# A change to a kernel

A Trainium2 kernel in raw Bass. Each change is traced through the code before it is run; then its result is given, and at the end why.

## The inputs

From the reference program:

~~~python
D_MODEL = 1024
BATCH = 1
SEQ = 1024
DEPTH = 1
DEC_BATCH = 8
DEC_SEQ = 4
PAST_LEN = 256
PAGE_SIZE = 128
MIX_WIDTH = D_MODEL
ATTN_WIDTH = MIX_WIDTH // 2
REC_WIDTH = MIX_WIDTH - ATTN_WIDTH
A_HEADS = 4
A_HD = ATTN_WIDTH // (2 * A_HEADS)
A_VD = 2 * A_HD
R_HEADS = 4
R_DK = REC_WIDTH // R_HEADS
R_DV = REC_WIDTH // R_HEADS
REC_CHUNK = 64
N_BUCKETS = 32
MAX_DISTANCE = 128
D_FF = ((8 * D_MODEL // 3 + 127) // 128) * 128
CONV_W = 3
Q_BLOCK = 128
EPS = 1e-6
IN_COLS = 3 * ATTN_WIDTH + 4 * REC_WIDTH
SPLITS = [ATTN_WIDTH, 2 * ATTN_WIDTH, 3 * ATTN_WIDTH,
          3 * ATTN_WIDTH + REC_WIDTH, 3 * ATTN_WIDTH + 2 * REC_WIDTH, 3 * ATTN_WIDTH + 3 * REC_WIDTH]
kernel_name = 'hymba_diffattn_hgrn2_convglu_step'
_drawn_inputs = setup_inputs
def setup_inputs(seed: int = 0) -> dict:
    key = jax.random.key(seed)
    ks = jax.random.split(key, 24)
    n_pages = PAST_LEN // PAGE_SIZE
    used = DEC_BATCH * n_pages
    n_phys = used + max(1, used // 4)
    nrm = lambda k, s, sc: jax.random.normal(k, s, jnp.float32) * sc
    page_table = jax.random.permutation(ks[0], n_phys)[:used].reshape(DEC_BATCH, n_pages).astype(jnp.int32)
    return {
        'x_prompt': nrm(ks[1], (BATCH, SEQ, D_MODEL), 1.0),
        'x_sample': nrm(ks[2], (DEC_BATCH, DEC_SEQ, D_MODEL), 1.0),
        'cache_k': nrm(ks[3], (DEPTH, n_phys, PAGE_SIZE, A_HEADS, 2, A_HD), 1.0),
        'cache_v': nrm(ks[4], (DEPTH, n_phys, PAGE_SIZE, A_HEADS, A_VD), 1.0),
        'page_table': page_table,
        'state_hgrn': nrm(ks[5], (DEPTH, DEC_BATCH, R_HEADS, R_DK, R_DV), 0.3),
        'state_conv': nrm(ks[6], (DEPTH, DEC_BATCH, CONV_W - 1, D_FF), 1.0),
        'rel_bias': nrm(ks[7], (N_BUCKETS, A_HEADS), 0.5),
        'norm1_g': 1.0 + nrm(ks[8], (DEPTH, D_MODEL), 0.02),
        'w_in': nrm(ks[9], (DEPTH, D_MODEL, IN_COLS), D_MODEL ** -0.5),
        'qk_norm_g': 1.0 + nrm(ks[10], (DEPTH, 2, 2, A_HD), 0.02),
        'lambda_qk': nrm(ks[11], (DEPTH, 4, A_HD), 0.1),
        'subln_g': 1.0 + nrm(ks[12], (DEPTH, A_VD), 0.02),
        'hgrn_lb': nrm(ks[13], (DEPTH + 1, REC_WIDTH), 0.1),
        'hgrn_onorm_g': 1.0 + nrm(ks[14], (DEPTH, R_DV), 0.02),
        'w_out': nrm(ks[15], (DEPTH, MIX_WIDTH, D_MODEL), MIX_WIDTH ** -0.5),
        'norm2_g': 1.0 + nrm(ks[16], (DEPTH, D_MODEL), 0.02),
        'w_gate': nrm(ks[17], (DEPTH, D_MODEL, D_FF), D_MODEL ** -0.5),
        'w_up': nrm(ks[18], (DEPTH, D_MODEL, D_FF), D_MODEL ** -0.5),
        'conv_w': nrm(ks[19], (DEPTH, CONV_W, D_FF), CONV_W ** -0.5),
        'conv_b': nrm(ks[20], (DEPTH, D_FF), 0.01),
        'w_down': nrm(ks[21], (DEPTH, D_FF, D_MODEL), D_FF ** -0.5),
    }
def setup_inputs(seed=0):
    import zlib
    import numpy as np
    out = dict(_drawn_inputs(seed))
    spreads = {}
    factors = {'qk_norm_g': 2.815,
     'subln_g': 5.941,
     'hgrn_onorm_g': 7.491,
     'norm2_g': 2.835,
     'conv_b': 8.0}
    for name, (base, spread) in spreads.items():
        noise = np.random.default_rng([zlib.crc32(name.encode()), seed]).standard_normal(out[name].shape)
        drawn = base * np.exp(spread * noise) if base else spread * noise
        out[name] = __import__('jax').numpy.asarray(drawn.astype(out[name].dtype))
    for name, factor in factors.items():
        out[name] = (out[name] * factor).astype(out[name].dtype)
    return out
~~~

## The kernel

This version passes the check below. Parts that the changes do not touch are left out, as marked.

~~~python
import math
from contextlib import ExitStack
import numpy as np
import concourse.bass as bass
from concourse import mybir
F32 = mybir.dt.float32
F32R = mybir.dt.float32r
I32 = mybir.dt.int32
ALU = mybir.AluOpType
ACT = mybir.ActivationFunctionType
AX = mybir.AxisListType
P = 128
D = 1024
KC = D // P
T = 1024
NB = 8
TS = 4
NS = NB * TS
TT = T + NS
NT = T // P
NPC = 3
PW = TT // NPC
H = 4
HD = 64
FW = H * P
PARTS = 7
FF = 2816
FC = FF // P
PAST = 256
# ... lines 30 to 35 left out
BW = 3 * P
NK = PAST + NS
# ... lines 38 to 44 stand in the diff
def piece(n):
    return slice(n * PW, (n + 1) * PW)
class Chain:
    def __init__(self, sem):
        self.sem, self.n = sem, 0
# ... lines 50 to 78 left out
    def sem(name):
        sems.append(nc.alloc_semaphore(name))
        return sems[-1]
# ... lines 82 to 84 left out
        nc.clear_and_free_semaphores(keep["last"])
    keep["last"], keep["sems"] = keep["sems"], []
# ... lines 87 to 96 left out
        last = nc.tensor.matmul(out, wlo[:, k, :], hi[:, k, :], start=False, stop=(k == chunks - 1))
    return last
Q_POS, K_POS, V_POS, F_POS, G_POS, RQ_POS, RI_POS = range(PARTS)
# ... lines 100 to 103 left out
HH_AT = ROOM
HL_AT = HH_AT + KC * TT
# ... lines 106 to 111 left out
L_USE = {0: 0, 1: 2, 2: 3, 3: 7, 4: 8, 5: 9, 6: 11, 7: 12}
SG_USE, U_USE, SO_USE, SU_USE, SA_USE, O_USE, SR_USE = 4, 5, 10, 13, 15, 17, 19
# ... lines 114 to 121 left out
def chunk_of(h, pos):
    return h * PARTS + pos
# ... lines 124 to 128 left out
def slot_of(ck):
    return 2 if ck == 2 else ck % 2
def weights_landed(ck):
    return 16 if ck == 2 else 16 * (ck // 2 + (1 if ck % 2 or ck < 2 else 0))
X_AT = [0, 1024, 2048, 3168, 4192, 5472, 7584, 8608, 9632]
# ... lines 134 to 149 stand in the diff
def level_tokens(l):
    return TT if l < SLEVELS else T
def trunk(nc, io, keep, room, at):
    with ExitStack() as ctx:
        sb, ps, sem = open_memory(nc, ctx, keep["sems"])
# ... lines 155 to 158 left out
        Q, K, ZV = part(0, TT), part(1056, TT), part(2112, TT)
        KTOK, V = tiles(3168, NT + 1), tiles(4320, NT + 1)
# ... lines 161 to 164 left out
        OA = part(15168, T)
        OR = part(16192, TT)
        ST = tiles(17248, NT + 1)
        SIN = tiles(18400, NB)
        E = part(19424, 2 * T).rearrange("p (m t) -> p m t", m=2)
# ... lines 170 to 176 left out
        hf = part(HF_AT, TT).rearrange("p (s w) -> p s w", s=NPC)
        SQK, LNK = part(SQK_AT, TT), part(LNK_AT, TT)
        skew = part(SKEW_AT, H * BW).rearrange("p (h w) -> p h w", h=H)
        lq = part(LQ_AT, 4 * HD).rearrange("p (a c) -> p a c", a=4)
        vrows = room[0:NVEC, VROWS_AT:VROWS_AT + P]
        lprod = part(LPROD_AT, 2 * HD).rearrange("p (a c) -> p a c", a=2)
        relrow = room[0:33, RELROW_AT:RELROW_AT + H * P].rearrange("p (h c) -> p h c", h=H)
        dist = room[0:33, DIST_AT:DIST_AT + BW]
        rel = sb("rel", [33, H])
# ... lines 186 to 190 left out
        smask = sb("smask", [P, 2, NS])
        xT = part(17632, KC * TT).rearrange("p (k t) -> p k t", k=KC)
        hh = at("h_hi", [P, KC, TT], HH_AT, F32R)
        hl = at("h_lo", [P, KC, TT], HL_AT, F32R)
# ... lines 195 to 202 stand in the diff
        KT = [at(f"s_KT{j}", [P, H, PAST], HH_AT + 4096 + 1024 * j) for j in range(4)]
        V_ROOM = [at(f"s_V{j}", [P, 2, FW], HH_AT + 8192 + 1024 * j) for j in range(4)] + kp
        QZ = at("s_QZ", [P, NB, H, 32], HH_AT + 12288)
        OV = at("s_OV", [P, 2, FW], HH_AT + 13312)
# ... lines 207 to 219 left out
        rx = sb("rx", [P, NT + 1])
# ... lines 221 to 229 left out
        zp = [ps(f"z_ps{b}", [P, 512]) for b in range(2)]
        S = ps("S", [P, 2, T])
        TA = ps("TA", [P, 512])
        TB = ps("TB", [P, 512])
        ms = [S[:, 0, 0:512], S[:, 1, 0:512]]
        rec = [S[:, 0, 512:T], S[:, 1, 512:T]]
        trs = zp
# ... lines 237 to 249 stand in the diff
        raw_in = [sem(f"raw_in{s}") for s in range(3)]
        whi_ready = sem("whi_ready")
        w_ready = sem("w_ready")
        z_ready = sem("z_ready")
        z_free = sem("z_free")
# ... lines 255 to 308 left out
        with nc.Block() as block:
            @block.sync
            def _(sp):
                def load(ck):
                    h, pos = divmod(ck, PARTS)
                    sp.dma_start(raw[slot_of(ck)][:, :, :], w_view[:, COLUMNS[pos], :, h, :]).then_inc(raw_in[slot_of(ck)], 16)
                def tokens(t):
                    src, rows = x_tile(io, t)
                    sp.dma_start(x[t][0:rows, :], src).then_inc(x_in[X_GROUP[t]], 16)
                def store_x(b):
                    cols = slice(BATCH * P * b, min(BATCH * P * (b + 1), TT))
# ... lines 320 to 337 left out
                    sp.wait_ge(or_normed, h + 1)
                    sp.dma_start(io["o_d"][H + h], OR).then_inc(or_stored, 16)
# ... lines 340 to 349 stand in the diff
                sp.dma_start(lq, io["lambda_qk"].broadcast_to([P, 4, HD])).then_inc(keep["late_in"], 16)
                sp.dma_start(pt[:, :], io["page_table"].rearrange("(o b) n -> o (b n)", o=1)).then_inc(table_in, 16)
                store_x(0)
                for ck in (3, 4):
                    sp.wait_ge(w_ready, ck - 1)
                    load(ck)
                store_x(1)
                sp.wait_ge(skew_ready, H)
# ... lines 358 to 363 stand in the diff
                    sp.dma_start(keep["bias"][:, h, :], shifted[:, 0:2 * P]).then_inc(keep["skewed"], 16)
                for ck in range(NCK):
                    h, pos = divmod(ck, PARTS)
                    if 2 < ck < NCK - 2:
                        sp.wait_ge(w_ready, ck + 1)
# ... lines 369 to 432 left out
            def _(pool):
                tt = nc.gpsimd.tensor_tensor
                def low(ck):
# ... lines 436 to 445 stand in the diff
                    mid = bl[:, :, 0, w - 1:w].broadcast_to([P, n // (2 * w), w])
                    tt(xl[:, :, 0, :], mid, bl[:, :, 0, :], ALU.subtract)
                    tt(xl[:, :, 1, :], bl[:, :, 1, :], mid, ALU.subtract).then_inc(d_ready, 1)
                def gated(h):
                    pool.wait_ge(gate_ready, h + 1)
                    tt(RG, RG, S2, ALU.mult).then_inc(rg_ready, 1)
# ... lines 452 to 458 left out
                def recurrence(h):
# ... lines 460 to 474 left out
                    if more:
                        low(chunk_of(h + 1, V_POS))
                    for l in (5, 6, 7):
                        u = L_USE[l - 4]
                        pool.wait_ge(rec_ready[u % 2], rec_use(h, u))
# ... lines 480 to 489 stand in the diff
                    if h == H - 1:
                        pool.wait_ge(z_ready, NPC * NCK)
                        nc.gpsimd.memset(QZ[:, :, :, :], 0.0).then_inc(qz_clear, 1)
                    recurrence(h)
                for d in range(2):
                    pool.wait_ge(mhi_ready, d + 1)
                    tt(m_lo[d][:, :, :], m_raw[:, d, :, :], m_hi[d][:, :, :].bitcast(F32), ALU.subtract).then_inc(mlo_ready, 1)
            @block.tensor
            def _(pe):
                mm = nc.tensor.matmul
                ident = keep["ident"]
                def unit(h, pos, n):
                    ck, k = chunk_of(h, pos), unit_of(h, pos, n)
                    if n == 0:
                        pe.wait_ge(w_ready, ck + 1)
                    pe.wait_ge(z_free, k - 1)
                    split_product(nc, zp[k % 2][:, 0:PW], whi[ck % 2], wlo[ck % 2], hh[:, :, piece(n)], hl[:, :, piece(n)]).then_inc(z_ready, 1)
                def sums(h, i, n):
                    j = sums_of(h, i, n)
# ... lines 509 to 514 stand in the diff
                        pe.wait_ge(qk_ln, j - 1)
                    src = SQK if (h, i) == (0, 1) else S1
                    mm(ms[j % 2][:, 0:PW], keep["blk"][:, :], src[:, piece(n)], start=True, stop=True).then_inc(qk_ms, 1)
                def to_tiles(bank, src, first, end):
                    for t in range(first, end):
                        rows = P if t < NT else NS
                        last = nc.tensor.transpose(bank[0:rows, (t - first) * P:(t - first + 1) * P], src[:, t * P:t * P + rows], ident[:, :])
                    return last
                def in_a(h, name, src, first, end):
                    if ta_use(h, name) > 1:
                        pe.wait_ge(ta_free, ta_use(h, name) - 1)
                    to_tiles(TA, src, first, end).then_inc(ta_ready, 1)
# ... lines 527 to 824 left out
                def turn_tokens(t, half):
                    rows, bank = P if t < NT else NS, (TA, TB)[half]
                    pe.wait_ge(x_in[X_GROUP[t]], X_LANDED[X_GROUP[t]])
                    if t:
                        pe.wait_ge(x_ev[half], t)
                    for j in range(4):
                        last = nc.tensor.transpose(bank[:, j * P:j * P + rows], x[t][0:rows, (half * 4 + j) * P:(half * 4 + j + 1) * P], ident[0:rows, 0:rows])
                    last.then_inc(x_tr[half], 1)
                def token_scales(b):
                    pe.wait_ge(rx_ready, b + 1)
                    if b:
                        pe.wait_ge(rb_ready, b)
                    for t in range(BATCH * b, BATCH * (b + 1)):
                        rows, at_col = P if t < NT else NS, (t - BATCH * b) * P
                        last = mm(xms[:, at_col:at_col + rows], rx[0:rows, t:t + 1].broadcast_to([rows, P]), ident[0:rows, 0:rows], start=True, stop=True)
                    last.then_inc(ms_ready, 1)
                def bias_rows(h):
                    if h >= 2:
# ... lines 843 to 850 stand in the diff
                    ck = "QKV".index(part)
                    u, whole = NPC * n + ck, piece(n)
                    if n == 0 and k == 0:
                        pe.wait_ge(w_ready, ck + 1)
# ... lines 855 to 862 stand in the diff
                    last = mm(out, wlo[ck][:, k, :], hh[:, k, whole], start=False, stop=(k == KC - 1))
                    if k == KC - 1:
                        last.then_inc(z_ready, 1)
                def first_units(n, steps):
                    for step in steps:
                        kind, rest = step[0], step[1:]
                        if kind in "QKV":
                            chunk(n, kind, int(rest))
                        elif kind == "T":
                            for half in ("a", "b") if len(rest) == 1 else (rest[1],):
                                turn_tokens(int(rest[0]), "ab".index(half))
# ... lines 874 to 890 stand in the diff
                first_units(2, UNITS_2)
# ... lines 892 to 897 left out
            def _(act):
                a = nc.scalar.activation
                link = keep["act_chain"].of(act)
                def high(ck):
                    s = slot_of(ck)
                    act.wait_ge(raw_in[s], weights_landed(ck))
                    if ck in (3, 4):
                        act.wait_ge(z_ready, unit_of(0, 4 - ck, NPC - 1) + 1)
                    elif ck > 4:
                        act.wait_ge(z_ready, NPC * (ck - 1))
                    a(whi[s][:, :, :], raw[s][:, :, :], ACT.Copy).then_inc(whi_ready, 1)
                def bank_of(k):
                    return first_z[k % NPC] if k < FIRST else zp[k % 2]
                def evict(h, pos, n, dst):
                    k = unit_of(h, pos, n)
                    act.wait_ge(z_ready, k + 1)
                    return a(dst[:, piece(n)], bank_of(k)[:, 0:PW], ACT.Copy)
                def squared(h, i, n, dst):
                    k = unit_of(h, i, n)
                    evict(h, i, n, dst)
                    if i and h:
                        act.wait_ge(qk_ms, 2 * NPC * h + n + 1)
                    squares = SQK if (h, i) == (0, 1) else S1
                    a(squares[:, piece(n)], bank_of(k)[:, 0:PW], ACT.Square).then_inc(z_free, 1)
# ... lines 922 to 1110 left out
                def token_squares(t):
                    rows = P if t < NT else NS
                    act.wait_ge(x_in[X_GROUP[t]], X_LANDED[X_GROUP[t]])
                    if t == 2 * BATCH:
                        act.wait_ge(x_tr[1], BATCH + 1)
# ... lines 1116 to 1177 stand in the diff
                squared(0, 1, 2, K)
                log(0, 0, 2)
# ... lines 1180 to 1184 left out
                evict(0, V_POS, 2, ZV).then_inc(z_free, 1)
# ... lines 1186 to 1191 left out
            def _(dve):
                v = nc.vector
                link = keep["dve_chain"].of(dve)
                def scale(h, i, z):
# ... lines 1196 to 1198 left out
                def from_a(h, name, dst, first, end):
                    rows = P if first < NT else NS
# ... lines 1201 to 1415 left out
                    link(v.tensor_tensor(sc[:, g, :], Sg[g][:, 0:NK], keep["sbias"][:, g, :], ALU.add))
# ... lines 1417 to 1482 left out
                def tokens_turned(t, half):
                    rows, bank = P if t < NT else NS, (TA, TB)[half]
# ... lines 1485 to 1493 stand in the diff
                    v.tensor_copy(rb0[:, cols], xms[:, 0:cols.stop - cols.start]).then_inc(rb_ready, 1)
                    dve.wait_ge(rb_ready, b + 1)
                def normed(n, k):
                    j = n * KC + k
                    if k == 0:
# ... lines 1499 to 1567 stand in the diff
                link(v.tensor_scalar(gsub, gsub, 1.0 - LAM_INIT, None, ALU.mult))
                scale(0, 0, Q)
                link(v.tensor_tensor(lsum[:, 0:1], lexp[:, 0:1], lexp[:, 1:2], ALU.subtract))
                link(v.tensor_scalar(keep["lam"][:, 0:1], lsum[:, 0:1], LAM_INIT, None, ALU.add))
# ... lines 1572 to 1585 left out
LAST = [("piece", 0), ("piece", 1), ("tile", 0), ("tile", 1), ("piece", 2)] + [("tile", t) for t in range(2, NT + 1)]
# ... lines 1587 to 1593 left out
def tail(nc, io, keep, room, at):
    with ExitStack() as ctx:
        sb, ps, sem = open_memory(nc, ctx, keep["sems"])
        names = ("g0", "u0", "g1", "u1", "d0", "d1")
        whi = {n: keep["m_hi"][k] for k, n in enumerate(names)}
        wlo = {n: keep["m_lo"][k] for k, n in enumerate(names)}
# ... lines 1600 to 1603 left out
        hh = at("f_hi", [P, KC, TT], HH_AT, F32R)
        hl = at("f_lo", [P, KC, TT], HL_AT, F32R)
        OA, OR = room[:, OA_AT:OA_AT + T], room[:, OR_AT:OR_AT + TT]
        acc = room[:, ACC_AT:ACC_AT + KC * TT].rearrange("p (k t) -> p k t", k=KC)
        OS, total, raw, o_first = keep["OS"], keep["total"], keep["m_raw"], keep["o_first"]
# ... lines 1609 to 1612 left out
        hf = gate[:, 0:TT].rearrange("p (s w) -> p s w", s=NPC)
# ... lines 1614 to 1624 left out
        x_back = keep["x_in"][1:1 + NPC]
# ... lines 1626 to 1630 left out
        o_in = keep["o_in"]
        osq_ready, oms_ready, orb_ready, on_ready = sem("osq_ready"), sem("oms_ready"), sem("orb_ready"), sem("osn_ready")
# ... lines 1633 to 1640 stand in the diff
        gs_ready = sem("gs_ready")
        u_ready, u_free = sem("u_ready"), sem("u_free")
# ... lines 1643 to 1669 left out
        with nc.Block() as block:
# ... lines 1671 to 1847 left out
            def _(act):
                a = nc.scalar.activation
                def high(d):
                    if d >= 6:
                        act.wait_ge(low_ready, 12)
                    act.wait_ge(raw_in[d % 3], 16 * (d // 3 + 1))
                    a(ohi[d], raw[:, d % 3, :, :], ACT.Copy).then_inc(mhi_ready, 1)
# ... lines 1855 to 1869 left out
                def part_source(n, k):
                    w = T - n * PW if n == NPC - 1 and k < H else PW
                    cols = slice(n * PW, n * PW + w)
# ... lines 1873 to 1877 left out
                def part_high(i):
                    n, k = O_SPLITS[i]
                    src, cols = part_source(n, k)
                    if k in (H - 1, 2 * H - 1):
                        if k == 2 * H - 1:
                            act.wait_ge(orn_ready, n + 1)
                    else:
# ... lines 1885 to 1891 stand in the diff
                    a(total[:, piece(n)], gp[n][:, 0:PW], ACT.Ln, bias=keep["eps"][:, 0:1], scale=1.0 / P).then_inc(sln_ready, 1)
                act.wait_ge(oms_ready, 1)
                a(rs[:, 1, :, :], oms[:, 0:H * NS].rearrange("p (h t) -> p h t", h=H), ACT.Ln, bias=keep["eps"][:, 0:1], scale=1.0 / P).then_inc(orb_ready, 1)
                act.wait_ge(sln_ready, NPC)
                for n in range(NPC):
# ... lines 1897 to 1904 stand in the diff
                        if n == 0:
                            if d + 3 < KC:
                                high(d + 3)
                            part_high(KC + 2 * d), part_high(KC + 2 * d + 1)
                        square(n, d)
                        if n == 1 and d == 0:
                            act.wait_ge(on_ready, 1)
                            a(hh[:, 0:H, new], OS[:, :, :], ACT.Copy).then_inc(ohi_ready, 1)
# ... lines 1913 to 1962 left out
                for t in range(NT + 1):
# ... lines 1964 to 1970 left out
                    a(ybuf[t % 5][0:w, 4 * P:8 * P], yp[t % 2][1][0:w, :], ACT.Copy).then_inc(y_free[1], 1)
                    act.wait_ge(y_free[0], turned_before + t + 1)
                    act.wait_ge(y_free[1], turned_before + t + 1)
# ... lines 1974 to 1979 left out
            def _(dve):
                v = nc.vector
                link = keep["dve_chain"].of(dve)
# ... lines 1983 to 1989 stand in the diff
                    j = n * KC + d
# ... lines 1991 to 1993 left out
                    else:
                        dve.wait_ge(total_ready, j)
                        v.tensor_tensor(total[:, piece(n)], total[:, piece(n)], sq[j % 2], ALU.add).then_inc(total_ready, 1)
                def scale(n, k):
                    j = n * KC + k
                    if k == 0:
                        dve.wait_ge(rb_ready, NPC + n + 1)
# ... lines 2001 to 2004 left out
                def split_low(n, k):
                    j = n * KC + k
                    dve.wait_ge(hi_ready, before + j + 1)
                    v.tensor_tensor(hl[:, k, piece(n)], hf[:, j % NPC, :], hh[:, k, piece(n)].bitcast(F32), ALU.subtract).then_inc(lo_ready, 1)
                def part_low(i):
                    n, k = O_SPLITS[i]
                    w = T - n * PW if n == NPC - 1 and k < H else PW
                    cols = slice(n * PW, n * PW + w)
                    if k == H - 1:
                        src = OA[:, cols]
                    elif k == 2 * H - 1:
                        src = OR[:, cols]
                    else:
# ... lines 2018 to 2037 stand in the diff
                            sum_up(n, d)
                        if n == 1 and d == 1:
                            dve.wait_ge(ohi_ready, 1)
                            v.tensor_tensor(hl[:, 0:H, new], OS[:, :, :], hh[:, 0:H, new].bitcast(F32), ALU.subtract).then_inc(olo_ready, 1)
# ... lines 2042 to 2055 left out
                def group(g, first, link):
                    def w(j, c):
                        return keep["vec"][:, bass.ds(g * G2 + (VECTORS["conv_w"][0] + j * FC + c), 1)]
                    def convolve(c):
                        bias = keep["vec"][:, bass.ds(g * G2 + (VECTORS["conv_b"][0] + c), 1)]
# ... lines 2061 to 2079 left out
                    def low(c):
                        dve.wait_ge(ah_ready, g * 2 + (c + 1))
                        v.tensor_tensor(alo[c][:, :], prod, ahi[c][:, :].bitcast(F32), ALU.subtract).then_inc(al_ready, 1)
# ... lines 2083 to 2123 left out
    half = np.arange(P) // HD
# ... lines 2125 to 2157 left out
def program(nc, arrays):
    io = {}
    for name, a in arrays.items():
        io[name] = nc.dram_tensor(name, a.shape, mybir.dt.from_np(a.dtype), kind="ExternalInput").ap()
    for name, shape in OUTPUTS:
        io[name] = nc.dram_tensor(name, shape, F32, kind="ExternalOutput").ap()
    for name, shape in SCRATCH:
        io[name] = nc.dram_tensor(name, shape, F32, kind="Internal").ap()
    with ExitStack() as ctx:
        sb = open_memory(nc, ctx, [])[0]
        keep = {n: sb(n, shape, dt) for n, shape, dt in (
# ... lines 2169 to 2171 left out
            ("vec", [P, NVEC], F32), ("QS", [P, H, NS], F32), ("KN", [P, H, NS], F32), ("OS", [P, H, NS], F32))}
        keep["bias"] = keep["bias_room"][:, 0:H * 2 * P].rearrange("p (h c) -> p h c", h=H)
        keep["sems"], keep["last"] = [], []
# ... lines 2175 to 2183 stand in the diff
        keep["skewed"] = ctx.enter_context(nc.semaphore("skewed"))
# ... lines 2185 to 2188 left out
        def at(name, shape, first, dt=F32):
            return nc.alloc_sbuf_tensor_at(name, shape, dt, offset=base + 4 * first)
# ... lines 2191 to 2207 left out
~~~

## The check

Each version is built for the chip and then run in the instruction-level simulator with its race detector on. The run must end, and the outputs must be finite and agree with the reference within bounds. A version can fail by a data race, a semaphore race, a deadlock, NaN or inf, wrong values, a read of memory that it has not written, or a refusal by the build. The simulator fills memory that was never written with NaN and refuses most reads of bytes that still belong to an earlier tile. The race detector takes semaphore waits and drains, with what follows from them, as order. Queue order serves between TensorE's matmuls and transposes, except in the row-tile case below; on another engine it does not order a compute instruction's write after an earlier compute instruction's read, whatever the distance. It also counts as data races, when nothing orders them, two engines on one PSUM bank and 32-partition quadrant, reads included; two matmuls from different row tiles of one tiling mode into one bank and quadrant; and two Pool instructions in which different Q7 cores both read or both write the same 16 partitions, the cores being counted from each operand's start partition. A wait on an engine's compute instruction covers its earlier compute instructions. Most reads of SBUF or PSUM bytes last written under another tensor's name are refused, padding included.

## Change 1, to the kernel above

~~~diff
--- before.py
+++ after.py
@@ -38,7 +38,7 @@
 VECTORS = {"norm1_g": (0, KC), "norm2_g": (8, KC), "conv_w": (16, 3 * FC), "conv_b": (82, FC), "qk_norm_g": (104, 2),
            "subln_g": (106, 1), "hgrn_onorm_g": (107, 1), "hgrn_lb": (108, 2 * H)}
 NVEC = 116
-TABLES = 15
+TABLES = 7
 def vector(keep, name):
     first, rows = VECTORS[name]
     return keep["vec"][:, first:first + rows]
@@ -134,16 +134,11 @@
 RB_AT, HF_AT, W2_AT, SKEW_AT, LQ_AT = 10656, 11712, 12768, 15840, 17376
 VROWS_AT, LPROD_AT, RELROW_AT, DIST_AT = 5216, 5344, 6528, 7040
 SQK_AT, LNK_AT, OLD_SQ_AT = 4192, 7584, 3168
-X_GROUP = [0, 1, 2, 3, 4, 5, 6, 6, 6]
-X_LANDED = [32, 16, 16, 16, 16, 16, 48]
+X_GROUP = [0, 1, 2, 3, 3, 3, 4, 4, 4]
+X_LANDED = [32, 16, 16, 48, 48]
 BATCH = 3
-LOW_ON_POOL = [n * KC + k for n in range(NPC) for k in range(KC) if n or k > 4]
-def lows(pool, j):
-    return len([i for i in range(j + 1) if (i in LOW_ON_POOL) == pool])
-UNITS_0 = ["Q0", "T3", "Q1", "Q2", "K0", "Q3", "K1", "T4a", "K2", "Q4", "V0", "T4b", "K3", "V1", "Q5", "V2", "T5a", "K4", "V3", "Q6", "T5b",
-           "K5", "V4", "Q7", "K6", "V5", "R1", "K7", "V6", "V7", "B2", "B3"]
-UNITS_1 = ["Q0", "Q1", "Q2", "K0", "T6", "Q3", "K1", "T7a", "Q4", "K2", "V0", "T7b", "Q5", "K3", "V1", "T8a", "Q6", "K4", "V2", "T8b", "Q7",
-           "R2", "K5", "V3", "K6", "V4", "K7", "V5", "V6", "V7", "Sq0", "Sk0"]
+UNITS_0 = ["T3", "Q0", "Q1", "T4", "Q2", "Q3", "T5", "Q4", "Q5", "Q6", "Q7", "R1"] +           ["K0", "K1", "T6a", "K2", "K3", "T6b", "B0", "B1", "K4", "K5", "T7a", "K6", "K7", "B2", "V0", "V1", "T7b", "V2", "V3", "T8a", "V4", "V5", "T8b", "V6", "V7", "B3"]
+UNITS_1 = [f"Q{k}" for k in range(KC)] + ["R2"] + [f"K{k}" for k in range(KC)] + ["E0"] + [f"V{k}" for k in range(KC)] + ["Sq0", "Sk0"]
 UNITS_2 = [f"Q{k}" for k in range(KC)] + ["Sq1", "Sk1"] + [f"K{k}" for k in range(KC)] + ["Sq2"] + [f"V{k}" for k in range(4)] + ["Sk2"] + [f"V{k}" for k in range(4, KC)]
 def blocks_of(x, w, n):
     return x[:, 0:n].rearrange("p (b s w) -> p b s w", s=2, w=w // 2)
@@ -195,8 +190,8 @@
         raw = [at(f"w_raw{s}", [P, KC, P], W2_AT if s == 2 else W_AT + s * D) for s in range(3)]
         whi = [at(f"w_hi{s}", [P, KC, P], W2_AT + D if s == 2 else W_AT + (2 + s) * D, F32R) for s in range(3)]
         wlo = [at(f"w_lo{s}", [P, KC, P], W2_AT + 2 * D if s == 2 else W_AT + (4 + s) * D, F32R) for s in range(3)]
-        sdist = [at(f"sdist{t}", [33, NK], HL_AT + (t // 2) * TT + PW + (t % 2) * NK) for t in range(TS)]
-        selrow = at("selrow", [33, TS, P], HL_AT + 2 * TT + PW)
+        selrow = keep["bias_room"][0:33, 0:TS * P].rearrange("p (t c) -> p t c", t=TS)
+        sdist = [keep["bias_room"][0:33, TS * P:TS * P + NK]] + [z[0:33, 2 * PW:2 * PW + NK] for z in (Q, K, ZV)]
         early_sq = at("early_sq", [P, D], HL_AT + 3 * TT + PW, mybir.dt.bfloat16)
         late_sq = part(OLD_SQ_AT, D)
         kp = [at(f"s_kp{j}", [P, 2, FW], HH_AT + 1024 * j) for j in range(4)]
@@ -237,13 +232,14 @@
         Sg = [S[:, 0, 0:512], S[:, 1, 0:512]]
         xms = S[:, 1, 0:512]
         first_z = zp + [S[:, 1, 512:T]]
-        pvec, psb = S[:, 1, 512:512 + NVEC], zp[1][:, 0:NK]
+        pvec, psb = S[:, 1, 512:512 + NVEC], S[:, 0, 0:NK]
         pb = [S[:, 0, 512 * (h % 2):512 * (h % 2) + BW] for h in range(H)]
         x_in = keep["x_in"]
         x_tr, x_ev = keep["turned"], keep["evicted"]
         rb_ready, hf_ready, hi_ready, lo_ready = keep["rb_ready"], keep["hf_ready"], keep["hi_ready"], keep["lo_ready"]
+        vec_in = sem("vec_in")
         tables_in, rel_ready, tab_ready, skew_ready = sem("tables_in"), sem("rel_ready"), sem("tab_ready"), sem("skew_ready")
-        std_ready = sem("std_ready")
+        std_ready, sbias_ready = sem("std_ready"), sem("sbias_ready")
         ms_ready = sem("ms_ready")
         rx_ready = sem("rx_ready")
         x_stored = sem("x_stored")
@@ -340,10 +336,19 @@
                 sp.dma_start(keep["ident"][:, :], io["c_ident"]).then_inc(x_in[0], 16)
                 for t in range(BATCH):
                     tokens(t)
-                for ck in range(3):
-                    load(ck)
-                for t in range(BATCH, NT + 1):
+                load(0)
+                for t in range(BATCH, 2 * BATCH):
                     tokens(t)
+                load(1), load(2)
+                for t in range(2 * BATCH, NT + 1):
+                    tokens(t)
+                sp.wait_ge(std_ready, 1)
+                sp.wait_ge(x_ev[1], BATCH)
+                sp.dma_start(rel[0:32, :], io["rel_bias"]).then_inc(tables_in, 16)
+                sp.dma_start(dist, io["c_dist"]).then_inc(tables_in, 16)
+                for t in range(TS):
+                    sp.dma_start(sdist[t], io["c_sdist"][:, t, :]).then_inc(tables_in, 16)
+                sp.dma_start(smask[:, :, :], io["c_smask"]).then_inc(tables_in, 16)
                 for name in ("blk", "lmask", "rowmask", "rowsel"):
                     sp.dma_start(keep[name][:, :], io[f"c_{name}"]).then_inc(keep["late_in"], 16)
                 sp.dma_start(keep["slmask"][:, :, :], io["c_slmask"]).then_inc(keep["late_in"], 16)
@@ -358,6 +363,7 @@
                 sp.dma_start(io["skew"].rearrange("h p w -> p h w"), skew).then_inc(keep["skewed"], 16)
                 store_x(2)
                 sp.wait_ge(keep["skewed"], 16)
+                sp.wait_ge(tab_ready, H + 2)
                 for h in range(H):
                     flat = io["skew"][h].rearrange("p w -> (p w)")
                     shifted = flat[P - 1:P - 1 + P * (BW - 1)].rearrange("(p w) -> p w", w=BW - 1)
@@ -436,10 +442,6 @@
                     s = slot_of(ck)
                     pool.wait_ge(whi_ready, ck + 1)
                     tt(wlo[s][:, :, :], raw[s][:, :, :], whi[s][:, :, :].bitcast(F32), ALU.subtract).then_inc(w_ready, 1)
-                def token_low(j):
-                    n, k = divmod(j, KC)
-                    pool.wait_ge(hi_ready, j + 1)
-                    tt(hl[:, k, piece(n)], hf[:, j % NPC, :], hh[:, k, piece(n)].bitcast(F32), ALU.subtract).then_inc(lo_ready[1], 1)
                 def distances(h, l):
                     n, w = level_tokens(l), 2 ** l // 2
                     bl, xl = blocks_of(B, 2 ** l, n), blocks_of(X[(l - 1) % 4], 2 ** l, n)
@@ -480,10 +482,6 @@
                         distances(h, l)
                     if more:
                         low(chunk_of(h + 1, F_POS))
-                for pos in (Q_POS, K_POS, V_POS):
-                    low(chunk_of(0, pos))
-                for j in LOW_ON_POOL:
-                    token_low(j)
                 low(chunk_of(0, F_POS))
                 for h in range(H):
                     attention(h)
@@ -509,6 +507,7 @@
                     if j == 0:
                         pe.wait_ge(keep["late_in"], 6 * 16)
                         pe.wait_ge(skew_ready, H)
+                        pe.wait_ge(sbias_ready, 1)
                         pe.wait_ge(rb_ready, NPC)
                     pe.wait_ge(z_free, unit_of(h, i, n) + 1)
                     if j >= 2:
@@ -843,8 +842,10 @@
                         pe.wait_ge(skew_ready, h - 1)
                     mm(pb[h], relrow[:, h, :], dist, start=True, stop=True).then_inc(tab_ready, 1)
                 def sample_bias():
+                    pe.wait_ge(skew_ready, H - 1)
+                    pe.wait_ge(rel_ready, 2)
                     for t in range(TS):
-                        last = mm(psb, selrow[:, t, :], sdist[t][:, :], start=(t == 0), stop=(t == TS - 1))
+                        last = mm(psb, selrow[:, t, :], sdist[t], start=(t == 0), stop=(t == TS - 1))
                     last.then_inc(tab_ready, 1)
                 def chunk(n, part, k):
                     j = n * KC + k
@@ -855,8 +856,7 @@
                     if n and k == 0:
                         pe.wait_ge(z_free, u - 2)
                     if ck == 0:
-                        on_pool = j in LOW_ON_POOL
-                        pe.wait_ge(lo_ready[1 if on_pool else 0], lows(on_pool, j))
+                        pe.wait_ge(lo_ready, j + 1)
                     out = first_z[ck][:, 0:PW]
                     mm(out, whi[ck][:, k, :], hh[:, k, whole], start=(k == 0), stop=False)
                     mm(out, whi[ck][:, k, :], hl[:, k, whole], start=False, stop=False)
@@ -874,17 +874,17 @@
                         elif kind == "R":
                             token_scales(int(rest))
                         elif kind == "B":
+                            if rest == "0":
+                                pe.wait_ge(rel_ready, 1)
                             bias_rows(int(rest))
+                        elif kind == "E":
+                            sample_bias()
                         else:
                             sums(0, "qk".index(rest[0]), int(rest[1]))
-                turn_tokens(0, 0), turn_tokens(0, 1)
-                pe.wait_ge(tables_in, 16 * TABLES)
+                for t in range(BATCH):
+                    turn_tokens(t, 0), turn_tokens(t, 1)
+                pe.wait_ge(vec_in, 16 * len(VECTORS))
                 nc.tensor.transpose(pvec, vrows, ident[0:NVEC, 0:NVEC]).then_inc(tab_ready, 1)
-                pe.wait_ge(rel_ready, 1)
-                sample_bias()
-                turn_tokens(1, 0), turn_tokens(1, 1)
-                bias_rows(0), bias_rows(1)
-                turn_tokens(2, 0), turn_tokens(2, 1)
                 token_scales(0)
                 first_units(0, UNITS_0)
                 first_units(1, UNITS_1)
@@ -1116,62 +1116,67 @@
                     junk = early_sq if t < 2 * BATCH else late_sq
                     link(a(junk[0:rows, :], x[t][0:rows, :], ACT.Square, accum_out=rx[0:rows, t:t + 1]))
                 def token_norms(b):
-                    cols = rx[:, BATCH * b:BATCH * (b + 1)]
-                    a(cols, cols, ACT.Sqrt, bias=keep["eps"][:, 0:1], scale=1.0 / D).then_inc(std_ready, 1)
+                    whole = BATCH if b < NPC - 1 else BATCH - 1
+                    cols = rx[:, BATCH * b:BATCH * b + whole]
+                    if b == 0:
+                        act.wait_ge(x_ev[0], 1)
+                    last = a(cols, cols, ACT.Sqrt, bias=keep["eps"][:, 0:1], scale=1.0 / D)
+                    if whole < BATCH:
+                        last = a(rx[0:NS, NT:NT + 1], rx[0:NS, NT:NT + 1], ACT.Sqrt, bias=keep["eps"][0:NS, 0:1], scale=1.0 / D)
+                    last.then_inc(std_ready, 1)
                 def token_high(n, k):
                     j = n * KC + k
                     act.wait_ge(hf_ready, j + 1)
                     a(hh[:, k, piece(n)], hf[:, j % NPC, :], ACT.Copy).then_inc(hi_ready, 1)
+                def tokens_turned(t, half):
+                    rows, bank = P if t < NT else NS, (TA, TB)[half]
+                    act.wait_ge(x_tr[half], t + 1)
+                    a(xT[:, 4 * half:4 * half + 4, t * P:t * P + rows], bank[:, :].rearrange("p (k c) -> p k c", k=4)[:, :, 0:rows], ACT.Copy).then_inc(x_ev[half], 1)
                 def skew_copy(h):
-                    act.wait_ge(tab_ready, 3 + h)
+                    act.wait_ge(tab_ready, 2 + h)
                     a(skew[:, h, :], pb[h], ACT.Copy).then_inc(skew_ready, 1)
-                act.dma_start(rel[0:32, :], io["rel_bias"]).then_inc(tables_in, 16)
-                for t in range(TS):
-                    act.dma_start(sdist[t][:, :], io["c_sdist"][:, t, :]).then_inc(tables_in, 16)
-                act.dma_start(dist, io["c_dist"]).then_inc(tables_in, 16)
                 for name, view in (("norm1_g", "o (k p) -> (o k) p"), ("norm2_g", "o (k p) -> (o k) p"), ("conv_w", "o j (c p) -> (o j c) p"),
                                    ("conv_b", "o (c p) -> (o c) p"), ("qk_norm_g", "o a m d -> (o a) (m d)"), ("subln_g", "o p -> o p"),
                                    ("hgrn_onorm_g", "o p -> o p"), ("hgrn_lb", "a (h p) -> (a h) p")):
                     first, rows = VECTORS[name]
                     src = io[name] if view == "o p -> o p" else io[name].rearrange(view, **({"p": P} if "(k p)" in view or "(c p)" in view or "(h p)" in view else {}))
-                    act.dma_start(vrows[first:first + rows, :], src).then_inc(tables_in, 16)
-                act.dma_start(smask[:, :, :], io["c_smask"]).then_inc(tables_in, 16)
-                act.wait_ge(rel_ready, 1)
+                    act.dma_start(vrows[first:first + rows, :], src).then_inc(vec_in, 16)
                 for t in range(BATCH):
                     token_squares(t)
                 token_norms(0)
                 high(0)
-                token_high(0, 0), high(1), token_high(0, 1), token_high(0, 2), high(2), token_high(0, 3)
+                token_high(0, 0), tokens_turned(3, 0), token_high(0, 1)
                 token_squares(3)
-                token_high(0, 4)
+                token_high(0, 2), tokens_turned(4, 0), token_high(0, 3)
                 token_squares(4)
-                token_high(0, 5)
+                token_high(0, 4), tokens_turned(5, 0), token_high(0, 5)
                 token_squares(5)
                 token_norms(1)
-                token_high(0, 6), token_high(0, 7)
+                token_high(0, 6), high(1), token_high(0, 7)
+                high(2)
+                squared(0, 0, 0, Q)
+                token_high(1, 0), tokens_turned(6, 0)
+                token_squares(6)
+                token_high(1, 1), token_high(1, 2)
                 skew_copy(0), skew_copy(1)
-                token_high(1, 0)
-                squared(0, 0, 0, Q)
-                token_high(1, 1)
+                tokens_turned(7, 0)
+                token_squares(7)
+                token_high(1, 3), token_high(1, 4)
                 squared(0, 1, 0, K)
-                token_high(1, 2)
-                evict(0, V_POS, 0, ZV).then_inc(z_free, 1)
-                token_squares(6)
-                token_high(1, 3)
-                skew_copy(2), skew_copy(3)
-                token_squares(7)
-                token_high(1, 4)
+                token_high(1, 5), tokens_turned(8, 0)
                 token_squares(8)
                 token_norms(2)
-                for k in range(5, KC):
-                    token_high(1, k)
-                token_high(2, 0), token_high(2, 1)
+                token_high(1, 6), token_high(1, 7)
+                skew_copy(2)
+                evict(0, V_POS, 0, ZV).then_inc(z_free, 1)
+                skew_copy(3)
                 squared(0, 0, 1, Q)
-                token_high(2, 2), token_high(2, 3)
+                for k in range(4):
+                    token_high(2, k)
                 squared(0, 1, 1, K)
-                token_high(2, 4), token_high(2, 5)
+                for k in range(4, KC):
+                    token_high(2, k)
                 evict(0, V_POS, 1, ZV).then_inc(z_free, 1)
-                token_high(2, 6), token_high(2, 7)
                 log(0, 0, 0), log(0, 1, 0)
                 squared(0, 0, 2, Q)
                 log(0, 0, 1), log(0, 1, 1)
@@ -1485,9 +1490,13 @@
                     dve.wait_ge(x_tr[half], t + 1)
                     v.tensor_copy(xT[:, 4 * half:4 * half + 4, t * P:t * P + rows], bank[:, :].rearrange("p (k c) -> p k c", k=4)[:, :, 0:rows]).then_inc(x_ev[half], 1)
                 def token_inverse(b):
-                    cols = rx[:, BATCH * b:BATCH * (b + 1)]
+                    whole = BATCH if b < NPC - 1 else BATCH - 1
+                    cols = rx[:, BATCH * b:BATCH * b + whole]
                     dve.wait_ge(std_ready, b + 1)
-                    v.reciprocal(cols, cols).then_inc(rx_ready, 1)
+                    last = v.reciprocal(cols, cols)
+                    if whole < BATCH:
+                        last = v.reciprocal(rx[0:NS, NT:NT + 1], rx[0:NS, NT:NT + 1])
+                    last.then_inc(rx_ready, 1)
                 def token_scales(b):
                     cols = slice(BATCH * P * b, min(BATCH * P * (b + 1), TT))
                     dve.wait_ge(ms_ready, b + 1)
@@ -1499,69 +1508,71 @@
                         for half in range(2):
                             dve.wait_ge(x_ev[half], BATCH * (n + 1))
                     if j >= NPC:
-                        on_pool = j - NPC in LOW_ON_POOL
-                        dve.wait_ge(lo_ready[1 if on_pool else 0], lows(on_pool, j - NPC))
+                        dve.wait_ge(lo_ready, j - NPC + 1)
                     v.scalar_tensor_tensor(hf[:, j % NPC, :], xT[:, k, piece(n)], vector(keep, "norm1_g")[:, k:k + 1], rb0[:, piece(n)], ALU.mult, ALU.mult)\
                      .then_inc(hf_ready, 1)
                 def token_low(n, k):
                     j = n * KC + k
                     dve.wait_ge(hi_ready, j + 1)
-                    v.tensor_tensor(hl[:, k, piece(n)], hf[:, j % NPC, :], hh[:, k, piece(n)].bitcast(F32), ALU.subtract).then_inc(lo_ready[0], 1)
+                    v.tensor_tensor(hl[:, k, piece(n)], hf[:, j % NPC, :], hh[:, k, piece(n)].bitcast(F32), ALU.subtract).then_inc(lo_ready, 1)
+                def weight_low(ck):
+                    dve.wait_ge(whi_ready, ck + 1)
+                    v.tensor_tensor(wlo[ck][:, :, :], raw[ck][:, :, :], whi[ck][:, :, :].bitcast(F32), ALU.subtract).then_inc(w_ready, 1)
                 v.memset(keep["eps"][:, :], EPS)
-                v.memset(rx[:, :], 1.0)
                 v.memset(keep["ones"][:, :], 1.0)
                 v.memset(ATS[:, :], 0.0)
                 v.memset(selrow[:, :, :], 0.0)
                 link(v.memset(rel[32:33, :], MASKED))
-                dve.wait_ge(tables_in, 16 * TABLES)
-                v.tensor_copy(relrow, rel[:, :].rearrange("p (h o) -> p h o", o=1).broadcast_to([33, H, P]))
-                for t in range(TS):
-                    for b in range(4):
-                        out = selrow[:, t, 32 * b:32 * b + 32].rearrange("p (h m t) -> p h m t", h=H, m=2)[:, :, :, t]
-                        last = v.tensor_copy(out, rel[:, :].rearrange("p (h o) -> p h o", o=1).broadcast_to([33, H, 2]))
-                last.then_inc(rel_ready, 1)
-                tokens_turned(0, 0), tokens_turned(0, 1)
+                for t in range(BATCH):
+                    tokens_turned(t, 0), tokens_turned(t, 1)
                 dve.wait_ge(tab_ready, 1)
                 link(v.tensor_copy(keep["vec"][:, :], pvec))
-                tokens_turned(1, 0), tokens_turned(1, 1)
-                dve.wait_ge(tab_ready, 2)
-                v.tensor_copy(keep["sbias"][:, :, 0:PAST], psb[:, 0:PAST].rearrange("p (o c) -> p o c", o=1).broadcast_to([P, 2, PAST]))
-                v.tensor_tensor(keep["sbias"][:, :, PAST:NK], psb[:, PAST:NK].rearrange("p (o c) -> p o c", o=1).broadcast_to([P, 2, NS]), smask[:, :, :], ALU.add)
-                tokens_turned(2, 0), tokens_turned(2, 1)
                 token_inverse(0)
                 token_scales(0)
-                normed(0, 0), normed(0, 1), token_low(0, 0), normed(0, 2), token_low(0, 1), normed(0, 3), token_low(0, 2)
-                tokens_turned(3, 0)
-                normed(0, 4), token_low(0, 3)
-                tokens_turned(3, 1)
-                normed(0, 5), token_low(0, 4)
-                tokens_turned(4, 0)
-                normed(0, 6)
-                tokens_turned(4, 1)
+                normed(0, 0), normed(0, 1)
+                weight_low(0)
+                token_low(0, 0), tokens_turned(3, 1)
+                for k in range(1, KC):
+                    if k + 1 < KC:
+                        normed(0, k + 1)
+                    token_low(0, k)
+                    if k in (3, 5):
+                        tokens_turned(4 if k == 3 else 5, 1)
                 token_inverse(1)
-                normed(0, 7)
-                tokens_turned(5, 0), tokens_turned(5, 1)
+                weight_low(1)
                 token_scales(1)
-                normed(1, 0), normed(1, 1), normed(1, 2)
-                tokens_turned(6, 0), tokens_turned(6, 1)
-                normed(1, 3), normed(1, 4)
-                tokens_turned(7, 0)
-                normed(1, 5)
-                tokens_turned(7, 1)
+                weight_low(2)
+                dve.wait_ge(tables_in, 16 * TABLES)
+                v.tensor_copy(relrow, rel[:, :].rearrange("p (h o) -> p h o", o=1).broadcast_to([33, H, P])).then_inc(rel_ready, 1)
+                normed(1, 0), tokens_turned(6, 1)
+                for k in range(KC):
+                    if k + 1 < KC:
+                        normed(1, k + 1)
+                    token_low(1, k)
+                    if k in (2, 5):
+                        tokens_turned(7 if k == 2 else 8, 1)
                 token_inverse(2)
-                normed(1, 6)
-                tokens_turned(8, 0)
-                normed(1, 7)
-                tokens_turned(8, 1)
-                token_scales(2)
+                for t in range(TS):
+                    out = selrow[:, t, :].rearrange("p (b h m t) -> p b h m t", b=4, h=H, m=2)
+                    for b in range(4):
+                        last = v.tensor_copy(out[:, b, :, :, t], rel[:, :].rearrange("p (h o) -> p h o", o=1).broadcast_to([33, H, 2]))
+                last.then_inc(rel_ready, 1)
                 dve.wait_ge(keep["late_in"], 6 * 16)
                 link(v.tensor_tensor(lprod, lq[:, 0:4:2, :], lq[:, 1:4:2, :], ALU.mult))
                 link(v.tensor_tensor(lbm[:, :], lbr[:, 0, :], lbr[:, 1, :], ALU.max))
                 v.tensor_reduce(lsum[:, :], lprod, AX.X, ALU.add)
                 for i in range(2):
                     v.tensor_tensor(lbr[:, i, :], lbr[:, i, :], lbm[:, :], ALU.subtract)
+                token_scales(2)
+                normed(2, 0)
                 for k in range(KC):
-                    normed(2, k)
+                    if k + 1 < KC:
+                        normed(2, k + 1)
+                    token_low(2, k)
+                    if k == 3:
+                        dve.wait_ge(tab_ready, H + 2)
+                        v.tensor_copy(keep["sbias"][:, :, 0:PAST], psb[:, 0:PAST].rearrange("p (o c) -> p o c", o=1).broadcast_to([P, 2, PAST]))
+                        v.tensor_tensor(keep["sbias"][:, :, PAST:NK], psb[:, PAST:NK].rearrange("p (o c) -> p o c", o=1).broadcast_to([P, 2, NS]), smask[:, :, :], ALU.add)                         .then_inc(sbias_ready, 1)
                 dve.wait_ge(skew_ready, H)
                 v.tensor_copy(keep["far"][:, :], skew[:, :, 0])
                 link(v.tensor_scalar(gqk[:, 0:1], gqk[:, 0:1], HD ** -0.5, None, ALU.mult))
@@ -1633,8 +1644,8 @@
         ohi_ready, olo_ready = sem("ohi_ready"), sem("olo_ready")
         rsq_ready, total_ready = sem("rsq_ready"), sem("total_ready")
         ms_ready, ln_ready = sem("f_ms_ready"), sem("f_ln_ready")
-        rb_ready, hf_ready, hi_ready, lo_ready = keep["rb_ready"], keep["hf_ready"], keep["hi_ready"], keep["lo_ready"][0]
-        before, lo_before, turned_before = NPC * KC, lows(False, NPC * KC - 1), NT + 1
+        rb_ready, hf_ready, hi_ready, lo_ready = keep["rb_ready"], keep["hf_ready"], keep["hi_ready"], keep["lo_ready"]
+        before, lo_before, turned_before = NPC * KC, NPC * KC, NT + 1
         w_ready = sem("f_w_ready")
         scr_clear, scr_in = sem("scr_clear"), sem("scr_in")
         g_ready, g_free = sem("g_ready"), sem("g_free")
@@ -1885,7 +1896,7 @@
                         act.wait_ge(o_in[n], 32)
                     a(hh[:, k, cols], src, ACT.Copy).then_inc(part_ready, 1)
                 a(rs[:, 0, :, :], OS[:, :, :], ACT.Square).then_inc(osq_ready, 1)
-                for i in range(4):
+                for i in range(KC - 1):
                     part_high(i)
                 for n in range(NPC):
                     act.wait_ge(srm_ready, n + 1)
@@ -1897,8 +1908,7 @@
                     a(total[:, piece(n)], total[:, piece(n)], ACT.Exp, scale=-0.5).then_inc(srb_ready, 1)
                 act.wait_ge(orb_ready, 1)
                 a(rs[:, 1, :, :], rs[:, 1, :, :], ACT.Exp, scale=-0.5).then_inc(orb_ready, 1)
-                for i in range(4, KC):
-                    part_high(i)
+                part_high(KC - 1)
                 high(2)
                 for n in range(NPC):
                     for d in range(KC):
@@ -1983,7 +1993,7 @@
                 def add(n, d):
                     j = n * KC + d
                     if d == 0:
-                        dve.wait_ge(x_back[n], 32)
+                        dve.wait_ge(x_back[n], X_LANDED[1 + n] + 16)
                     dve.wait_ge(m_ready, j + 1)
                     v.tensor_tensor(acc[:, d, piece(n)], acc[:, d, piece(n)], up[j % NPC][:, 0:PW], ALU.add).then_inc(m_free, 1)
                 def sum_up(n, d):
@@ -2018,20 +2028,19 @@
                         src = o_first[:, O_ORDER.index(k), :] if n == 0 else acc[:, k, cols]
                     dve.wait_ge(part_ready, i + 1)
                     v.tensor_tensor(hl[:, k, cols], src, hh[:, k, cols].bitcast(F32), ALU.subtract).then_inc(low_ready, 1)
-                for i in range(4):
+                for i in range(KC - 1):
                     part_low(i)
                 for n in range(NPC):
                     dve.wait_ge(srb_ready, n + 1)
                     v.tensor_tensor(OR[:, piece(n)], OR[:, piece(n)], total[:, piece(n)], ALU.mult).then_inc(orn_ready, 1)
-                for i in range(4, KC):
-                    part_low(i)
+                part_low(KC - 1)
                 dve.wait_ge(orb_ready, 2)
                 v.scalar_tensor_tensor(OS[:, :, :], OS[:, :, :], vector(keep, "subln_g"), rs[:, 1, :, :], ALU.mult, ALU.mult).then_inc(on_ready, 1)
                 for n in range(NPC):
                     for d in range(KC):
+                        add(n, d)
                         if n == 0:
                             part_low(KC + 2 * d), part_low(KC + 2 * d + 1)
-                        add(n, d)
                         if d:
                             sum_up(n, d - 1)
                         if d == KC - 1:
@@ -2175,9 +2184,9 @@
         for name in ("dve", "act", "pool"):
             keep[f"{name}_chain"] = Chain(ctx.enter_context(nc.semaphore(f"{name}_done")))
         keep["x_in"] = [ctx.enter_context(nc.semaphore(f"x_in{g}")) for g in range(len(X_LANDED))]
-        for name in ("turned", "evicted", "lo_ready"):
+        for name in ("turned", "evicted"):
             keep[name] = [ctx.enter_context(nc.semaphore(f"{name}{b}")) for b in range(2)]
-        for name in ("rb_ready", "hf_ready", "hi_ready"):
+        for name in ("rb_ready", "hf_ready", "hi_ready", "lo_ready"):
             keep[name] = ctx.enter_context(nc.semaphore(name))
         keep["raw_in"] = [ctx.enter_context(nc.semaphore(f"raw_in_{s}")) for s in range(3)]
         keep["late_in"] = ctx.enter_context(nc.semaphore("late_in"))
~~~

### Trace

1. The diff in order.
 - `TABLES` 15→7; `X_GROUP`/`X_LANDED` regrouped to five semaphores; `lows` goes; new `UNITS_0/1`.
 - `selrow` and `sdist` move from the h_lo region to `bias_room` and the tails of Q, K, ZV.
 - `psb` moves from zp[1] to S bank 0; new `vec_in`, `sbias_ready`.
 - SP: new load order, table DMAs behind `std_ready` and `x_ev[1]`, plus a `tab_ready` wait before the bias DMAs.
 - Pool: `low` of chunks 0..2 and `token_low` go to DVE.
 - PE: `sums` waits `sbias_ready`, `sample_bias` becomes E0, one `lo_ready`.
 - ACT: half-0 turns for t≥3, `token_norms` split by rows, reordered list. DVE: no rx memset, new list.
 - Tail: seven parts first, `add` before `part_low`, `x_back` count, `lo_before`.

2. DMA counts. `tables_in`: rel, dist, four sdist, smask = 7, and `TABLES` = 7. `vec_in`: eight names, `len(VECTORS)` = 8. x_in[0] receives ident and tile 0, 32; x_in[3] tiles 3..5, 48; x_in[4] tiles 6..8, 48. Each wait asks for the full sum. The tail uses x_in[1:4], waiting 16+16, 16+16, 48+16, which matches the old rule of one more DMA per group. These agree.

3. Do the moved sdist tiles hit live x tiles? Q+704..992 lies in x[0] (0..1023); K gives 1760..2048, in x[1]; ZV gives 2816..3104, over x[2] up to 3071 and short of x[3] at 3168. SP waits `std_ready` 1, so the squares of x[0..2] are done, and `x_ev[1]` ≥ 3, whose DVE copy follows PE's last transpose of tile 2. Q piece 2 is written by `squared(0, 0, 2, Q)` after `z_ready` for a unit PE issues after E0; K and ZV likewise. Reads are ordered before the overwrite.

4. bias_room. selrow takes 0..511, sdist[0] 512..799, inside the 1024 words that `keep["bias"]` views. The memset precedes `link(v.memset(rel...))`, whose wait covers it; the copies then write the t columns (4·4·2·4 = 128). E0 waits `rel_ready` 2. The bias DMAs wait `tab_ready` ≥ 6: pvec 1, B0..B3 2..5, E0 6. The name is the same tensor. Clean.

5. PSUM. psb shares S bank 0 with pb[0], pb[2] and ms[0]. E0 waits `skew_ready` 3, so skew_copy(2) has read pb[2]; skew_copy(3) reads the next bank. `sums` j=0 waits `sbias_ready`, so DVE has read psb. pvec shares the V bank; V0 follows Q0's lo_ready, which follows the linked pvec copy. TA is now read by ACT: PE's next turn waits `x_ev[0]`, and later users follow `normed(2,0)`, which waits for 9 on both halves and feeds lo_ready. No bank conflict is left.

6. Mixed incrementers. x_ev[0] gets 1..3 from DVE, 4..9 from ACT. ACT's fourth waits `x_tr[0]` 4, which PE gives only after `x_ev[0]` 3. w_ready gets 1..3 from DVE, then Pool: chunk 3 waits whi_ready 4, ACT's high(3) waits z_ready of K piece 2, after PE has waited w_ready 3. Both are ordered.

7. Deadlock, first trips. PE: T0..2, pvec, R0, T3, Q0, Q1, T4. T4a wants x_ev[0] 4: ACT turns (3,0) after token_high(0,0). T4b wants x_ev[1] 4: DVE turns (3,1) after token_low(0,0). T5b wants x_ev[1] 5: DVE turns (4,1) after token_low(0,3), which asks for token_high(0,3); ACT's preceding turn (4,0) needs only Q1, lo_ready 2. Then std_ready 2, weight_low(1) against high(1) after token_high(0,6), R1 after Q7. All proceed.

8. Middle trips. ACT: token_high(1,0) needs normed(1,0), behind the tables, whose SP waits are long met. Turn (6,0) needs T6a after K1, w_ready 2. skew_copy(0),(1) need B0, B1, rel_ready 1. B2 needs skew_ready 1. DVE's turn (7,1) at k=2 needs T7b, after V1; nothing there waits on later DVE work. token_high(1,4) needs normed(1,4), after that turn. Turn (8,0) needs T8a and x_ev[0] 8. skew_copy(3) needs B3, skew_ready 2. Progress continues.

9. Last trips. Q of n=1 waits z_free 1, R2 rx_ready 3, K z_free 2, E0 skew_ready 3 and rel_ready 2, V z_free 3. Sq0 waits sbias_ready, which DVE gives after token_low(2,3), needing token_high(2,3); ACT reaches it after squared(0,0,1,Q), which needs z_ready 4 only. No cycle.

10. hf reuse and removed waits. normed j waits lo_ready j−2, so slot j%3 is free; token_low reads after hi_ready. Without the rx memset, column 8 has 32 written rows; Sqrt, reciprocal and `token_scales` touch only those rows. ACT needs eps: `x_ev[0]` ≥ 1 follows DVE's memset. early_sq covers hl k=3, columns 352..863, first rewritten by token_low(1,3) after hi_ready, later than the linked squares.

11. Tail. lo_ready now ends at 24 and `lo_before` is 24. Could seven parts hang? `part_high` with k=7 waits orn_ready, which DVE gives only after seven lows; that hangs only if k=7 is among the first seven. `O_SPLITS` stands in left-out lines; the split at `KC - 1` fits k=7 being the eighth. `add` before `part_low`: n=0 parts read o_first, OA or OR while add(0,d) writes acc piece 0, and parts 8+ read pieces 1, 2 of acc, OA or OR. SP's condition for x_back[0] is left out.

12. The riskiest new access is sdist in the Q/K/ZV tails, closed by `x_ev[1]`, `std_ready` and E0's place before piece 2. The residual risk is the left-out tail order. The printed lines show no fault, so a pass is forecast.

Verdict before the run: it passes the check (chance of passing: 80 in 100).

### Result

The version passed the check. It also gave the right result on a Trainium2 chip.

## Why change 1 passed

A near version failed with a data race:

~~~text
RaceCondition: Single-core race (core 0)
READ(eps) without proper synchronization with prior op WRITE(eps) which is DVE instruction #1, but this READ is only synchronized with DVE instructions through #0.
Prior Instruction I-5903 : DVE Memset out=[dt.float32@eps_set:[[1, 128], [1, 1]]] mode=Const constant=897988541 
Current Instruction I-4917 : ACT Activation wait:S[act_done]>=3 out=[dt.float32@rx_set:[[9, 128], [1, 3]]] in=[dt.float32@rx_set:[[9, 128], [1, 3]], dt.float32@eps_set:[[1, 128], [1, 1]], 0.0009765625, 0] func=ActivationFunctionType.Sqrt  update:S[std_ready]++1
~~~

From that version to this one (the hunks that bear on the fault; 6 others are left out):

~~~diff
--- before.py
+++ after.py
@@ -1116,4 +1119,6 @@
                     whole = BATCH if b < NPC - 1 else BATCH - 1
                     cols = rx[:, BATCH * b:BATCH * b + whole]
+                    if b == 0:
+                        act.wait_ge(x_ev[0], 1)
                     last = a(cols, cols, ACT.Sqrt, bias=keep["eps"][:, 0:1], scale=1.0 / D)
                     if whole < BATCH:
~~~

The easiest place to break was the bias operand of the first ACT Sqrt. `v.memset(keep["eps"][:, :], EPS)` runs on DVE and `token_norms(0)` reads `keep["eps"]` on ACT. In the earlier kernel ACT passed `act.wait_ge(rel_ready, 1)` before its squares, and DVE raised `rel_ready` after that memset. The change deletes this ACT wait.

The passing version adds, for `b == 0`, `act.wait_ge(x_ev[0], 1)`. The first `x_ev[0]` increment comes from DVE's `tokens_turned(0, 0)`, issued after the memset. By the check's rule, a wait on an engine's compute instruction covers its earlier compute instructions.

The near version lacked those two lines. Its message names the pair: a DVE Memset writing eps as DVE instruction #1, and an ACT Sqrt over three rx columns whose only printed wait is `S[act_done]>=3`. ACT was synchronized with DVE "only" "through #0". The squares' wait on x tile DMAs says nothing about DVE.

The near version also differed in 6 hunks that are left out here. Its message does not show whether those would have failed (not run). In the passing code the new `sdist` tails are guarded by `std_ready` 1 and `x_ev[1]` 3.

The trace in hindsight. The forecast was right. Step 10 decided it: "`x_ev[0]` ≥ 1 follows DVE's memset" is exactly the order that the near version lacked. Step 12 ranks the `sdist` tails as riskiest; the one fault a run shows was on eps. Recounted: `tables_in` 7 and `vec_in` 8 DMAs, `tab_ready` 6 at E0, `sdist` at 704, 1760 and 2816 with 288 words each, `lo_before` 24, `low_ready` 12 after d=1. Step 11 rested on the left-out `O_SPLITS` and on SP's unseen condition for `x_back[0]`; the simulator pass settles both doubts for the checker.

To carry over. When a change deletes a cross-engine wait placed early in an engine's list, check every later read on that engine of a constant that another engine writes, such as an activation's bias tile, and find the wait that now covers that write.
